# A change to a kernel

A Trainium2 kernel in Tile. Each change is traced through the code before it is run; then its result is given, and at the end why.

## The inputs

From the reference program:

~~~python
D_MODEL = 1024
BATCH = 1
SEQ = 2048
DEPTH = 1
DEC_BATCH = 8
DEC_SEQ = 4
PAST_LEN = 16384
PAGE_SIZE = 128
MIX_WIDTH = D_MODEL
DN_WIDTH = MIX_WIDTH // 2
DN_HEADS = 4
DN_HEAD_DIM = DN_WIDTH // DN_HEADS
GLA_WIDTH = MIX_WIDTH - DN_WIDTH
GLA_HEADS = 4
GLA_HEAD_DIM = GLA_WIDTH // GLA_HEADS
GLA_GATE_RANK = 16
GLA_GATE_NORM = 16.0
CONV_WIDTH = 4
DN_CHUNK = 64
GLA_CHUNK = 16
D_FF = 4 * D_MODEL
EPS = 1e-6
IN_SIZES = (3 * DN_WIDTH, DN_WIDTH, DN_HEADS, DN_HEADS, GLA_WIDTH, GLA_WIDTH, GLA_WIDTH, GLA_WIDTH, GLA_GATE_RANK)
IN_COLS = 3 * DN_WIDTH + DN_WIDTH + 2 * DN_HEADS + 4 * GLA_WIDTH + GLA_GATE_RANK
kernel_name = "hymba_gdn_gla_adaln_step"
_drawn_inputs = setup_inputs
def setup_inputs(seed: int = 0) -> dict:
    key = jax.random.key(seed)
    ks = jax.random.split(key, 24)
    nrm = jax.random.normal
    dt = jnp.exp(jax.random.uniform(ks[10], (DEPTH, DN_HEADS)) * (math.log(0.1) - math.log(0.001)) + math.log(0.001))
    return {
        "x_prompt": nrm(ks[0], (BATCH, SEQ, D_MODEL), jnp.float32),
        "x_sample": nrm(ks[1], (DEC_BATCH, DEC_SEQ, D_MODEL), jnp.float32),
        "state_dn_conv": nrm(ks[2], (DEPTH, DEC_BATCH, CONV_WIDTH - 1, 3 * DN_WIDTH), jnp.float32),
        "state_dn": 0.5 * nrm(ks[3], (DEPTH, DEC_BATCH, DN_HEADS, DN_HEAD_DIM, DN_HEAD_DIM), jnp.float32),
        "state_gla": 0.5 * nrm(ks[4], (DEPTH, DEC_BATCH, GLA_HEADS, GLA_HEAD_DIM, GLA_HEAD_DIM), jnp.float32),
        "c_prompt": nrm(ks[5], (BATCH, D_MODEL), jnp.float32),
        "c_sample": nrm(ks[6], (DEC_BATCH, D_MODEL), jnp.float32),
        "w_ada": 0.5 * D_MODEL ** -0.5 * nrm(ks[7], (DEPTH, D_MODEL, 6 * D_MODEL), jnp.float32),
        "b_ada": 0.01 * nrm(ks[8], (DEPTH, 6 * D_MODEL), jnp.float32),
        "w_norm1": 1.0 + 0.02 * nrm(ks[9], (DEPTH, D_MODEL), jnp.float32),
        "w_in": D_MODEL ** -0.5 * nrm(ks[11], (DEPTH, D_MODEL, IN_COLS), jnp.float32),
        "w_conv": CONV_WIDTH ** -0.5 * nrm(ks[12], (DEPTH, CONV_WIDTH, 3 * DN_WIDTH), jnp.float32),
        "dn_a_log": jnp.log(jax.random.uniform(ks[13], (DEPTH, DN_HEADS), jnp.float32, 1.0, 16.0)),
        "dn_dt_bias": dt + jnp.log(-jnp.expm1(-dt)),
        "w_dn_norm": 1.0 + 0.02 * nrm(ks[14], (DEPTH, DN_HEAD_DIM), jnp.float32),
        "w_gla_g2": GLA_GATE_RANK ** -0.5 * nrm(ks[15], (DEPTH, GLA_GATE_RANK, GLA_WIDTH), jnp.float32),
        "b_gla_g": 0.1 * nrm(ks[16], (DEPTH, GLA_WIDTH), jnp.float32),
        "w_gla_norm": 1.0 + 0.02 * nrm(ks[17], (DEPTH, GLA_HEAD_DIM), jnp.float32),
        "w_o": MIX_WIDTH ** -0.5 * nrm(ks[18], (DEPTH, MIX_WIDTH, D_MODEL), jnp.float32),
        "w_norm2": 1.0 + 0.02 * nrm(ks[19], (DEPTH, D_MODEL), jnp.float32),
        "w_up": D_MODEL ** -0.5 * nrm(ks[20], (DEPTH, D_MODEL, D_FF), jnp.float32),
        "w_down": D_FF ** -0.5 * nrm(ks[21], (DEPTH, D_FF, D_MODEL), jnp.float32),
        "w_norm_f": 1.0 + 0.02 * nrm(ks[22], (D_MODEL,), jnp.float32),
    }
def setup_inputs(seed=0):
    import zlib
    import numpy as np
    out = dict(_drawn_inputs(seed))
    spreads = {}
    factors = {'w_dn_norm': 8.0, 'w_gla_norm': 8.0, 'w_norm2': 6.025, 'w_norm_f': 2.813}
    for name, (base, spread) in spreads.items():
        noise = np.random.default_rng([zlib.crc32(name.encode()), seed]).standard_normal(out[name].shape)
        drawn = base * np.exp(spread * noise) if base else spread * noise
        out[name] = __import__('jax').numpy.asarray(drawn.astype(out[name].dtype))
    for name, factor in factors.items():
        out[name] = (out[name] * factor).astype(out[name].dtype)
    return out
~~~

## The kernel

This version passes the check below. Parts that the changes do not touch are left out, as marked.

~~~python
from contextlib import ExitStack
import numpy as np
import concourse.bass as bass
import concourse.tile as tile
from concourse import mybir
from concourse._compat import with_exitstack
F32 = mybir.dt.float32
F32R = mybir.dt.float32r
BF16 = mybir.dt.bfloat16
I32 = mybir.dt.int32
AF = mybir.ActivationFunctionType
ALU = mybir.AluOpType
ADD, SUB, MUL, MAX, MIN = ALU.add, ALU.subtract, ALU.mult, ALU.max, ALU.min
P = 128
D = 1024
NG = 4
# ... lines 17 to 19 left out
OFF = [32, 0, 0, 0]
TG = [544, 512, 512, 512]
BLK = [[(0, 272), (272, 544)], [(0, 512)], [(0, 512)], [(0, 512)]]
NC32 = {}
NCB = {}
def _consts():
# ... lines 26 to 33 left out
    tri_s = np.zeros((P, 32)); tri_s[:32] = same & (j[:, None] <= j[None, :])
    same_s = np.zeros((P, 32)); same_s[:32] = same
    seq_s = np.zeros((P, 8)); seq_s[:32] = (j[:, None] // 4 == np.arange(8)[None, :])
    mas = np.zeros((P, 32)); mas[:32] = np.where(same & (j[:, None] <= j[None, :]), 0.0, -1e30)
# ... lines 38 to 52 stand in the diff
    b["reset"] = r
    def pack(d, at):
# ... lines 55 to 58 left out
        return np.concatenate(list(d.values()), axis=1).astype(np.float32)
    return pack(f, NC32), pack(b, NCB)
CF, CB = _consts()
@with_exitstack
def tile_trunk(ctx: ExitStack, tc: tile.TileContext, a: dict):
    nc = tc.nc
    V, S, G, T, Y = nc.vector, nc.scalar, nc.gpsimd, nc.tensor, nc.sync
    const = ctx.enter_context(tc.tile_pool(name="const", bufs=1))
    wp = ctx.enter_context(tc.tile_pool(name="wp", bufs=2))
    dp = ctx.enter_context(tc.tile_pool(name="dp", bufs=2, space=bass.MemoryType.DRAM))
    pp = ctx.enter_context(tc.tile_pool(name="pp", bufs=1, space=bass.MemoryType.PSUM))
    def gps():
        return pp.tile([P, 512], F32, name="gps", bufs=2)
    def mps():
        return pp.tile([P, 512], F32, name="mps", bufs=3)
    def cps():
        return pp.tile([P, 512], F32, name="cps", bufs=3)
    hp = ctx.enter_context(tc.tile_pool(name="hp", bufs=4))
    stage = ctx.enter_context(ExitStack())
# ... lines 78 to 99 stand in the diff
        o, n = NC32[k]
        return cf[:, o:o + n]
    def cbf(k):
# ... lines 103 to 109 stand in the diff
        t = const.tile(shape, F32, name=name)
        Y.dma_start(out=t, in_=a[name])
# ... lines 112 to 117 stand in the diff
    bg = load("b_gla", [P, 4])
    cst = load("st_conv", [P, 12, 8, 3])
    def sigm(x):
        V.tensor_scalar(out=x, in0=x, scalar1=1e18, scalar2=None, op0=MIN)
# ... lines 122 to 153 stand in the diff
        G.tensor_tensor(out=lo, in0=raw[:, 0:n], in1=hi.bitcast(F32), op=SUB)
        return hi.rearrange("p (k c) -> p k c", k=nk), lo.rearrange("p (k c) -> p k c", k=nk)
    def prod(ps, w, x, ks, xs):
        n = len(ks)
# ... lines 158 to 161 left out
    def proj(g, blk, h):
        w = split(a["w_in"][blk])
        out = []
        for c0, c1 in BLK[g]:
            ps = gps()
# ... lines 167 to 178 stand in the diff
        S.activation(out=r, in_=v, func=AF.Ln)
        S.activation(out=r, in_=r, func=AF.Exp, scale=-0.5)
# ... lines 181 to 190 stand in the diff
        rsqrt(rb[:, 0:tg], acc[:, 0:tg])
        return rb
    a1 = const.tile([P, 8, 9], F32, name="a1")
    a2 = const.tile([P, 8, 9], F32, name="a2")
# ... lines 195 to 250 stand in the diff
        vs = sms = None
        if g == 0:
# ... lines 253 to 265 stand in the diff
                    T.matmul(ps, lhsT=h[hh][:, 4 * q + kk, c0:c0 + P], rhs=w[:, kk, :],
                             start=(kk == 0 and i == 0), stop=(kk == 3 and i == 2))
            vd, sd = (vs, sms[:, 0:nsm]) if n < 0 else (v[:, n, :], sm[:, n, 0:nsm])
# ... lines 269 to 275 stand in the diff
    post, late = [], []
    def flush():
        now = late[:]
        late.clear()
        for f in now:
            f()
    def step(gemm, after=None):
        now = post[:]
        post.clear()
        gemm()
        flush()
        for f in now:
            f()
        if after:
            post.append(after)
    oscr = dp.tile([8, P, 2080], F32, name="oscr", bufs=1)
    zscr = dp.tile([8, P, 2080], F32, name="zscr", bufs=1)
    GC = [0, 544, 1056, 1568]
    def gate(g, ct, h, blk):
        for ps, c0, c1 in proj(g, blk, h):
# ... lines 296 to 300 left out
    def head_out(pso, r, sc, dst, dn, alloc=None):
        nt = sc.shape[-1]
        small = r < P
        on = sp.tile([32, 1, P], F32, name="rrs", bufs=1) if small else sp.tile([P, 4, P], F32, name="on", bufs=1)
        V.tensor_tensor(out=on[0:r, 0:nt], in0=pso, in1=sc.unsqueeze(2).broadcast_to([r, nt, P]), op=MUL)
        def rest():
# ... lines 307 to 320 left out
        V.tensor_scalar(out=t, in0=src, scalar1=mul, scalar2=add, op0=MUL, op1=ADD)
# ... lines 322 to 326 left out
    Y.dma_start(out=wg2, in_=a["w_g2"])
    G.memset(g2s.bitcast(F32), 0.0)
    V.tensor_copy(out=g2s[0:16], in_=wg2)
    V.tensor_copy(out=g2s[32:48], in_=wg2)
    V.tensor_tensor(out=g2s[64:80], in0=wg2, in1=g2s[0:16].bitcast(F32), op=SUB)
# ... lines 332 to 336 left out
        off = OFF[g]
        todo = [(sm, 4, P, off)] + ([(sms, 1, 32, 0)] if g == 0 else [])
        for src, nt, r, c in todo:
# ... lines 340 to 347 left out
    N4 = "p (n s) -> p n s"
    def gla_pre(g, hd):
        off, tg = OFF[g], TG[g]
        B = sp.tile([P, 544], F32, name="gB", bufs=1)
        for c0, c1 in BLK[g]:
# ... lines 353 to 360 left out
        V.tensor_tensor_scan(out=B[:, 0:tg], data0=cbf("reset")[:, 32 - off:32 - off + tg], data1=B[:, 0:tg],
                             initial=0.0, op0=MUL, op1=ADD)
# ... lines 363 to 367 left out
        V.tensor_tensor(out=arg.rearrange(B3, s=32), in0=Bb, in1=Bm.unsqueeze(2).broadcast_to([P, 16, 32]), op=SUB)
        Kd = sp.tile([P, 512], F32, name="gK")
        S.activation(out=Kd, in_=arg, func=AF.Exp, scale=-1.0 / 16)
        Qm = sp.tile([P, 512], F32, name="gQ")
        S.activation(out=Qm, in_=arg, func=AF.Exp, scale=1.0 / 16)
# ... lines 373 to 381 left out
        V.tensor_tensor(out=el.rearrange("p (n i) -> p n i", i=4), in0=Bl.unsqueeze(2).broadcast_to([P, 4, 4]), in1=Bm4, op=SUB)
        S.activation(out=ex, in_=ex, func=AF.Exp, scale=1.0 / 16)
        S.activation(out=el, in_=el, func=AF.Exp, scale=1.0 / 16)
        S.activation(out=eq, in_=Bm, func=AF.Exp, scale=1.0 / 16)
        S.activation(out=eb, in_=Bl, func=AF.Exp, scale=1.0 / 16)
# ... lines 387 to 391 left out
    def gla_k(g, hd, h, pre):
        off, Kd, kqs = OFF[g], pre[0], pre[6]
        for ps, c0, c1 in proj(g, (hd // 2) * 6 + hd % 2, h):
            l = max(c0, off)
            V.tensor_tensor(out=Kd[:, l - off:c1 - off], in0=Kd[:, l - off:c1 - off], in1=ps[:, l - c0:], op=MUL)
            if c0 < off:
                S.copy(out=kqs[:, 0], in_=ps[:, 0:32])
    def gla_q(g, hd, h, pre):
        off, Qm, kqs = OFF[g], pre[1], pre[6]
        for ps, c0, c1 in proj(g, (hd // 2) * 6 + 2 + hd % 2, h):
# ... lines 402 to 406 left out
    def gla_mix(g, hd, pre, v, vs):
        off = OFF[g]
# ... lines 409 to 411 left out
        V.tensor_tensor(out=kl.rearrange(B3, s=32), in0=Kd.rearrange(B3, s=32),
                        in1=el.unsqueeze(2).broadcast_to([P, 16, 32]), op=MUL)
        V.tensor_tensor(out=qd.rearrange(B3, s=32), in0=Qm.rearrange(B3, s=32),
                        in1=eq.unsqueeze(2).broadcast_to([P, 16, 32]), op=MUL)
# ... lines 416 to 424 left out
        ps = mps()
# ... lines 426 to 428 left out
        S.copy(out=kd, in_=ps.rearrange(N4, s=P))
# ... lines 430 to 441 left out
            o += I
        for I in range(4):
# ... lines 444 to 450 stand in the diff
            St = Sg[hd]
            if St is not None:
                T.matmul(po[:, n, :], lhsT=qd[:, n * P:(n + 1) * P], rhs=St, start=True, stop=False)
            T.matmul(po[:, n, :], lhsT=at[:, n, :], rhs=vv, start=(St is None), stop=True)
# ... lines 455 to 474 left out
        V.tensor_tensor(out=km, in0=kd.unsqueeze(1).broadcast_to([32, 8, P]),
                        in1=c32("seq_s")[0:32].unsqueeze(2).broadcast_to([32, 8, P]), op=MUL)
        V.tensor_tensor(out=S0, in0=S0, in1=dec.unsqueeze(2).broadcast_to([P, 8, P]), op=MUL)
# ... lines 478 to 482 left out
        Y.dma_start(out=out_ap, in_=S0)
    def gla_sample(hd, kqs, Bs, vv):
        b4 = "p (b s) -> p b s"
        qs = sp.tile([P, 32], F32, name="qs", bufs=1)
        ks = sp.tile([P, 32], F32, name="ks", bufs=1)
        S.activation(out=qs, in_=Bs, func=AF.Exp, scale=1.0 / 16)
        S.activation(out=ks, in_=Bs, func=AF.Exp, scale=-1.0 / 16)
        V.scalar_tensor_tensor(out=qs, in0=qs, scalar=SCALE, in1=kqs[:, 1], op0=MUL, op1=MUL)
        V.tensor_tensor(out=ks, in0=ks, in1=kqs[:, 0], op=MUL)
# ... lines 492 to 494 left out
        V.tensor_tensor(out=kl.rearrange(b4, s=4), in0=B4[:, :, 3:4].broadcast_to([P, 8, 4]), in1=B4, op=SUB)
        S.activation(out=kl, in_=kl, func=AF.Exp, scale=1.0 / 16)
        V.tensor_tensor(out=kl, in0=kl, in1=kqs[:, 0], op=MUL)
        S.activation(out=db, in_=B4[:, :, 3], func=AF.Exp, scale=1.0 / 16)
        S0, km = sample_tile(hd)
        Y.dma_start(out=S0, in_=a["st_gla"][:, hd])
        ps = cps()
# ... lines 502 to 504 left out
        V.tensor_copy(out=oi, in_=ps[:, 0:32])
        ps = cps()
        T.matmul(ps[0:32, 0:32], lhsT=ks, rhs=qs, start=True, stop=True)
        T.transpose(out=ps[0:32, P:2 * P], in_=kl, identity=ident)
        at = sp.tile([32, 32], F32, name="ats", bufs=1)
        V.tensor_tensor(out=at, in0=ps[0:32, 0:32], in1=c32("tri_s")[0:32], op=MUL)
        kd = sp.tile([32, P], F32, name="kds", bufs=1)
        V.tensor_copy(out=kd, in_=ps[0:32, P:2 * P])
        po = cps()[0:32, 0:P]
        T.matmul(po, lhsT=at, rhs=vv, start=True, stop=False)
        T.matmul(po, lhsT=oi, rhs=ident, start=False, stop=True)
# ... lines 516 to 519 left out
        head_out(po.unsqueeze(1), 32, ro[0:32, 0:1], oscr[4 + hd, :, 0:32], 1, cps)
        state_update(hd, S0, km, kd, vv, db, a["o_gla_s"][hd])
    negA = const.tile([P, 4], F32, name="negA")
# ... lines 523 to 530 stand in the diff
        av = src[:, :, 0:4].rearrange("p n h -> p h n")
        bv = src[:, :, 4:8].rearrange("p n h -> p h n")
        V.tensor_tensor(out=x, in0=av, in1=dnp[0:r, 4:8].unsqueeze(2).broadcast_to([r, 4, nt]), op=ADD)
        S.activation(out=e, in_=x, func=AF.Abs)
        S.activation(out=e, in_=e, func=AF.Exp, scale=-1.0)
        S.activation(out=e, in_=e, func=AF.Ln, bias=1.0)
        V.scalar_tensor_tensor(out=e, in0=x, scalar=0.0, in1=e, op0=MAX, op1=ADD)
        V.tensor_tensor(out=gd, in0=e, in1=negA[0:r].unsqueeze(2).broadcast_to([r, 4, nt]), op=MUL)
        S.activation(out=be, in_=bv, func=AF.Exp, scale=-1.0)
# ... lines 540 to 555 stand in the diff
        Gc = sp.tile([P, 16], F32, name="Gc")
        S.activation(out=eG, in_=ps[:, 0:16], func=AF.Exp)
        S.activation(out=eL, in_=pl[:, 0:16], func=AF.Exp)
# ... lines 559 to 570 stand in the diff
        if g == 0:
            gs = sp.tile([32, 4], F32, name="gs", bufs=1)
            bs = sp.tile([32, 4], F32, name="bs", bufs=1)
            dn_gates(sms.unsqueeze(1), 32, 1, gs.unsqueeze(2), bs.unsqueeze(2))
# ... lines 575 to 592 left out
            for hd in range(4):
                rb = sp.tile([P, P], F32, name="rb")
# ... lines 595 to 610 left out
    def conv(g, ct, blocks, dst):
        off, tg = OFF[g], TG[g]
        raw = sp.tile([P, 515], F32, name="craw", bufs=1)
        xs = None
        for ps, c0, c1 in blocks:
            if c0 < off:
                xs = sp.tile([P, 8, 7], F32, name="xs")
# ... lines 618 to 625 left out
        V.tensor_copy(out=halo[1][:, ct, :], in_=raw[:, 512:515])
        cp = dst[:, off:tg]
        V.tensor_scalar(out=cp, in0=raw[:, 0:512], scalar1=wconv[:, ct, 0:1], scalar2=None, op0=MUL)
# ... lines 629 to 637 left out
        e = sp.tile([P, 544], F32, name="ce", bufs=1)
        S.activation(out=e[:, 0:tg], in_=dst[:, 0:tg], func=AF.Exp, scale=-1.0)
        sigm(e[:, 0:tg])
        V.tensor_tensor(out=dst[:, 0:tg], in0=dst[:, 0:tg], in1=e[:, 0:tg], op=MUL)
    def bc4(x, hd, n=P):
# ... lines 643 to 650 stand in the diff
        return e.rearrange(N4, s=P)
    def dn_gm(hd):
        gm = sp.tile([P, 4, P], BF16, name="gm", bufs=1)
        G.tensor_tensor(out=gm[0:96], in0=sel[0:96, hd].unsqueeze(2).broadcast_to([96, 4, P]),
# ... lines 655 to 658 left out
    def dn_k(g, hd, d):
        off, tg = OFF[g], TG[g]
        kT = d["kT"][:, hd]
        gm = dn_gm(hd)
        ex = decay_mat(hd, gm, "mb")
        ps = mps()
# ... lines 665 to 671 left out
        V.tensor_tensor(out=d["kd"][:, hd], in0=pv, in1=bc4(d["kc"], hd), op=MUL)
        rsq(d["rk"][:, s4], d["sk"][:, s4], 1.0, EPS, P)
        V.tensor_tensor(out=d["c1"][:, s4], in0=d["be"][:, s4], in1=d["rk"][:, s4], op=MUL)
        V.scalar_tensor_tensor(out=d["nc"][:, s4], in0=d["c1"][:, s4], scalar=-1.0, in1=d["rk"][:, s4], op0=MUL, op1=MUL)
        V.tensor_tensor(out=d["c2"][:, s4], in0=d["nc"][:, s4], in1=d["eG"][:, s4], op=MUL)
        V.tensor_tensor(out=ex, in0=ex, in1=bc4(d["nc"], hd), op=MUL)
# ... lines 678 to 681 left out
        V.tensor_tensor(out=d["NL"][hd // 2][:, (hd % 2) * 4:(hd % 2) * 4 + 4, :], in0=pk, in1=ex, op=MUL)
    def dn_inverse(d):
# ... lines 684 to 689 left out
        Y.dma_start(out=Lb, in_=scr.rearrange("m b i j -> (m b) i j"))
        Tb = mp.tile([P, 4, 4, P], F32, name="Um")[0:64, 0:2].rearrange("p a b (c j) -> p (a b c) j", j=32)
        tb = sp.tile([64, 256], F32, name="tb", bufs=1)
        V.tensor_copy(out=Tb, in_=Lb)
# ... lines 694 to 700 left out
        Y.dma_start(out=scr2.rearrange("m b i j -> (m b) i j"), in_=Tb)
        Um_ = mp.tile([P, 4, 4, P], F32, name="Um")
        d["Um"] = Um_
        for hd in range(4):
            Tm = sp.tile([P, 4, P], F32, name="t2", bufs=3)
# ... lines 706 to 712 left out
            lo, up = [slice(q + 32, q + 64) for q in (0, 64)], [slice(q, q + 32) for q in (0, 64)]
# ... lines 714 to 717 left out
            yt = sp.tile([P, 4, P], F32, name="t2", bufs=3)
            for x, y in zip(up, lo):
                S.copy(out=yt[x, :, y], in_=ps[x, :, y])
            p1 = cps().rearrange(N4, s=P)
# ... lines 722 to 731 left out
            yt = sp.tile([P, 4, P], F32, name="t2", bufs=3)
# ... lines 733 to 740 left out
    def dn_q(g, hd, d):
        off, tg = OFF[g], TG[g]
        kT, qT = d["kT"][:, hd], d["qT", hd]
        s4 = slice(hd * 4, hd * 4 + 4)
# ... lines 745 to 751 stand in the diff
        pq = mps().rearrange(N4, s=P)
        for n in range(4):
            cc = slice(off + n * P, off + (n + 1) * P)
            T.matmul(pq[:, n, :], lhsT=kT[:, cc], rhs=qT[:, cc], start=True, stop=True)
        V.tensor_tensor(out=d["at"][:, hd], in0=pq, in1=ex, op=MUL)
        ps = mps()
        for n in range(4):
            T.transpose(out=ps[:, n * P:(n + 1) * P], in_=qT[:, off + n * P:off + (n + 1) * P], identity=ident)
        row_sumsq(ps.rearrange(N4, s=P), P, 4, d["sq"][:, s4])
# ... lines 761 to 766 left out
    def dn_v(g, hd, d):
        off, tg = OFF[g], TG[g]
        vT = d["vT", hd]
        ps = mps()
        for n in range(4):
            T.transpose(out=ps[:, n * P:(n + 1) * P], in_=vT[:, off + n * P:off + (n + 1) * P], identity=ident)
        V.tensor_tensor(out=d["vt"][:, hd], in0=ps.rearrange(N4, s=P), in1=bc4(d["c1"], hd), op=MUL)
        if g == 0:
            V.tensor_copy(out=d["qv"][:, hd, 1], in_=vT[:, 0:32])
    def dn_chain(g, d):
# ... lines 777 to 783 stand in the diff
                St = Sd[hd]
                cc = slice(c0, c0 + P)
                if St is not None:
                    ps = cps()[:, 0:P]
                    T.matmul(ps, lhsT=d["kT"][:, hd, cc], rhs=St, start=True, stop=True)
                    r = sp.tile([P, P], F32, name="rr", bufs=3)
                    V.scalar_tensor_tensor(out=r, in0=ps, scalar=c2[:, i:i + 1], in1=d["vt"][:, hd, n, :], op0=MUL, op1=ADD)
                else:
                    r = d["vt"][:, hd, n, :]
                ps = cps()[:, 0:P]
# ... lines 794 to 800 stand in the diff
                    T.matmul(po[:, hd, :], lhsT=d["qd"][:, hd, n * P:(n + 1) * P], rhs=St, start=False, stop=True)
                if St is None:
                    Sd[hd] = const.tile([P, P], F32, name="Sd%d" % hd)
# ... lines 804 to 819 left out
    def dn_sample(hd, kT, qT, vT, d):
# ... lines 821 to 823 left out
        Y.dma_start(out=S0, in_=a["st_dn"][:, hd])
        ps = cps()
# ... lines 826 to 834 left out
        V.tensor_tensor(out=cc[:, 0:1], in0=d["bs"][:, hd:hd + 1], in1=rk[:, 0:1], op=MUL)
        V.scalar_tensor_tensor(out=cc[:, 1:2], in0=cc[:, 0:1], scalar=-1.0, in1=rk[:, 0:1], op0=MUL, op1=MUL)
# ... lines 837 to 872 left out
        po = cps()[0:32, 0:P]
# ... lines 874 to 883 left out
    def prep_o(g, to, tz, hl=None, ks=range(8)):
        tg = TG[g]
        hi, lo = hl or [hp.tile([P, 8, 544], F32R, name="hb") for _ in range(2)]
        for k in ks:
            o = sp.tile([P, 544], F32, name=to)
            z = sp.tile([P, 544], F32, name=tz)
            Y.dma_start(out=o[:, 0:tg], in_=oscr[k, :, GC[g]:GC[g] + tg])
            Y.dma_start(out=z[:, 0:tg], in_=zscr[k, :, GC[g]:GC[g] + tg])
            V.tensor_tensor(out=o[:, 0:tg], in0=o[:, 0:tg], in1=z[:, 0:tg], op=MUL)
            S.copy(out=hi[:, k, 0:tg], in_=o[:, 0:tg])
            V.tensor_tensor(out=lo[:, k, 0:tg], in0=o[:, 0:tg], in1=hi[:, k, 0:tg].bitcast(F32), op=SUB)
        return hi, lo
    tasks = []
# ... lines 897 to 910 stand in the diff
            if g:
                ts.append(ts_tiles(g))
                for q in range(2):
                    proj_ts(g, 1, h, ts[1], q)
# ... lines 915 to 923 left out
        def next_pre(hd):
            if hd < 3:
                pre[hd + 1] = gla_pre(g, hd + 1)
        def mix(hd):
            gla_mix(g, hd, pre[hd], ts[hd // 2][0], ts[hd // 2][2])
            if hd == 0 and g < NG - 1:
# ... lines 930 to 938 stand in the diff
        d["kT"] = t[:, 0:2176].rearrange("p (h t) -> p h t", h=4)
        d["kd"] = t[:, 2176:4224].rearrange("p (h n t) -> p h n t", h=4, n=4)
        d["NL"] = [mp.tile([P, 8, P], F32, name="NL", bufs=2) for _ in range(2)]
# ... lines 942 to 951 left out
        for hd in range(4):
            step(lambda: gate(g, hd, h, 12 + (hd // 2) * 8 + 6 + hd % 2))
        step(ts_second, first_pre)
        d["vt"] = mp.tile([P, 4, 4, P], F32, name="vt")
# ... lines 956 to 962 stand in the diff
                    Y.dma_start(out=a["o_conv_s"], in_=cso)
                    for i in range(4):
                        tasks.append(lambda i=i: dn_sample(i, d["qv"][:, i, 2], d["qv"][:, i, 0], d["qv"][:, i, 1], d))
            step(lambda: gla_q(g, hd, h, pre[hd]), lambda hd=hd: next_pre(hd))
# ... lines 967 to 980 left out
    mp = ctx.enter_context(tc.tile_pool(name="mp2", bufs=1))
# ... lines 982 to 986 left out
    UX, UA = ["x%d" % i for i in range(8)], ["a%d" % i for i in range(8)]
    def gated_add(out, ps, gv, x, c0, c1, off):
        lo = max(c0, off)
# ... lines 990 to 996 left out
    def out_proj(g, oh, ol, xk):
        tg = TG[g]
        acc = sp.tile([P, 544], F32, name="cv")
        for k in range(8):
            w = split(a["w_o"][k])
            xr = sp.tile([P, 544], F32, name="xr")
            Y.dma_start(out=xr[:, 0:tg], in_=a["xT0"][:, k, :] if g == 0 else a["xT"][g - 1, :, k, :])
            for c0, c1 in BLK[g]:
                ps = bps()[:, 0:c1 - c0]
                prod(ps, w, (lambda q: oh[:, q, c0:c1], lambda q: ol[:, q, c0:c1]), range(8), range(8))
                gated_add(xk(k), ps, 16 + k, xr, c0, c1, OFF[g])
            if k == 0:
                flush()
            sq_add(acc[:, 0:tg], k, xk(k))
# ... lines 1011 to 1017 stand in the diff
            t = sp.tile([P, 544], F32, name="xr")
            V.scalar_tensor_tensor(out=t[:, off:tg], in0=xk(k)[:, off:tg], scalar=a2[:, k, 0:1], in1=rb[:, off:tg],
# ... lines 1020 to 1033 left out
    def up(w, g, hh, ah, f):
        for c0, c1 in BLK[g]:
# ... lines 1036 to 1038 left out
            S.activation(out=r, in_=ps, func=AF.Relu)
            S.activation(out=r, in_=r, func=AF.Square)
# ... lines 1041 to 1059 stand in the diff
        x1 = [[mp.tile([P, 2, 544], F32, name=t) for t in (UX, UA)[half][4 * i:4 * i + 4]] for i in range(2)]
        xs = [lambda k, x=x1[i], n=TG[gs[i]]: x[k // 2][:, k % 2, 0:n] for i in range(2)]
        if half == 0:
            o_next[1] = prep_o(1, "xo", "zo")
        hh = []
        for i, g in enumerate(gs):
            acc = out_proj(g, *o_next[i], xs[i])
            hh.append(None)
            late.append(lambda i=i, g=g, acc=acc: hh.__setitem__(i, norm2(g, acc, xs[i])))
        for ch in range(8):
            ah = [[mp.tile([P, 2, 544], F32R, name=t) for t in (UA, UX)[half][4 * i:4 * i + 4]] for i in range(2)]
            for its in (((0,), (1,)) if ch == 0 else ((0, 1),)):
                for f in range(4):
                    w = split(a["w_up"][ch * 4 + f])
                    for i in its:
                        up(w, gs[i], hh[i], ah[i], f)
                    flush()
            if ch < 7:
                for dq in range(4):
# ... lines 1079 to 1103 stand in the diff
    return np.ascontiguousarray(w.reshape(k // P, P, n // P, P).transpose(2, 1, 0, 3)).reshape(n // P, P, (k // P) * P)
def _layout(x):
    f = {}
    xp, xs = x["x_prompt"][0], x["x_sample"].reshape(32, D)
# ... lines 1108 to 1168 left out
~~~

## The check

Each version is built for the chip and then run in the instruction-level simulator with its race detector on. The run must end, and the outputs must be finite and agree with the reference within bounds. A version can fail by a data race, a semaphore race, a deadlock, NaN or inf, wrong values, a read of memory that it has not written, or a refusal by the build. The simulator fills memory that was never written with NaN and refuses most reads of bytes that still belong to an earlier tile. Tile gives a tile its slot at its first write; tiles of one tag take their slots in the order in which the code first writes them, while other ready work may be reordered; a deadlock over slots is found when the kernel is built. The race detector takes semaphore waits and drains, with what follows from them, as order. Queue order serves between TensorE's matmuls and transposes, except in the row-tile case below; on another engine it does not order a compute instruction's write after an earlier compute instruction's read, whatever the distance. It also counts as data races, when nothing orders them, two engines on one PSUM bank and 32-partition quadrant, reads included; two matmuls from different row tiles of one tiling mode into one bank and quadrant; and two Pool instructions in which different Q7 cores both read or both write the same 16 partitions, the cores being counted from each operand's start partition. A wait on an engine's compute instruction covers its earlier compute instructions. Most reads of SBUF or PSUM bytes last written under another tensor's name are refused, padding included.

## Change 1, to the kernel above

~~~diff
--- before.py
+++ after.py
@@ -38,15 +38,17 @@
     mbs = np.zeros((P, 32)); mbs[:32] = np.where(same & (j[:, None] > j[None, :]), 0.0, 1e30)
     f["tri_s"], f["same_s"], f["seq_s"], f["mas"], f["mbs"] = tri_s, same_s, seq_s, mas, mbs
     f["id32"] = np.tile(np.eye(32), (4, 1))
+    cum = (i[:, None] % 32 < 16) * 1.0
+    f["cum"], f["rest"], f["mrest"] = cum, 1.0 - cum, cum - 1.0
     b = {}
     b["identb"] = np.eye(P)
-    b["onesb"] = np.ones((P, P))
     b["ma"] = np.where(i[:, None] <= i[None, :], 0.0, -1e30)
     b["mb"] = np.where(i[:, None] > i[None, :], 0.0, 1e30)
     e = np.zeros((P, 16))
     for k in (0, 32, 64):
-        e[k:k + 16] = np.eye(16)
+        e[k:k + 32] = np.tile(np.eye(16), (2, 1))
     b["sel"] = e
+    b["cumb"] = np.repeat(i[:, None] % 32 < 16, P, 1) * 1.0
     r = np.ones((P, 544))
     r[:, 0:32:4] = 0.0
     r[:, 32::128] = 0.0
@@ -78,22 +80,21 @@
     mp = stage.enter_context(tc.tile_pool(name="mp", bufs=1))
     sp = stage.enter_context(tc.tile_pool(name="sp", bufs=2))
     S.preload_act_table_set("natural_log_exp_and_others")
-    cT = sp.tile([P, 512], F32, name="on", bufs=1)[:, 0:256].rearrange("p (k c) -> p k c", k=8)
-    Y.dma_start(out=cT, in_=a["cT"])
-    cf = const.tile([P, CF.shape[1]], F32, name="cf")
-    Y.dma_start(out=cf, in_=a["cf"])
     def ada_load(cb, wt):
         for hf in range(2):
             Y.dma_start(out=wt[hf], in_=a["w_ada"][hf * 512:hf * 512 + 512, cb * 512:cb * 512 + 512].rearrange("(k p) c -> p k c", p=P))
     xq0 = [mp.tile([P, 4, 512], F32, name=t) for t in ("vt", "Um")]
     wt0 = [hp.tile([P, 8, 544], F32, name="hb").rearrange("p k t -> p (k t)") for _ in range(2)]
     wt0 = [[w[:, i * 2048:i * 2048 + 2048].rearrange("p (k c) -> p k c", k=4) for i in range(2)] for w in wt0]
-    ada_load(0, wt0[0])
     for q in range(2):
         Y.dma_start(out=xq0[q], in_=a["xT0"][:, 4 * q:4 * q + 4, 32:544])
     xs0 = sp.tile([P, 512], F32, name="t2", bufs=3)[:, 0:256].rearrange("p (k t) -> p k t", k=8)
     Y.dma_start(out=xs0, in_=a["xT0"][:, :, 0:32])
-    ada_load(2, wt0[1])
+    cT = sp.tile([P, 512], F32, name="on", bufs=1)[:, 0:256].rearrange("p (k c) -> p k c", k=8)
+    Y.dma_start(out=cT, in_=a["cT"])
+    cf = const.tile([P, CF.shape[1]], F32, name="cf")
+    Y.dma_start(out=cf, in_=a["cf"])
+    ada_load(0, wt0[0])
     cb = const.tile([P, CB.shape[1]], BF16, name="cb")
     G.dma_start(out=cb, in_=a["cb"])
     def c32(k):
@@ -103,7 +104,7 @@
         o, n = NCB[k]
         return cb[:, o:o + n]
     ident, ones, triu = c32("ident"), c32("ones"), c32("triu")
-    identb, onesb = cbf("identb"), cbf("onesb")
+    identb = cbf("identb")
     sel = cbf("sel").rearrange("p (h n) -> p h n", h=4)
     tmask = triu.bitcast(I32)
     def load(name, shape):
@@ -112,6 +113,10 @@
         return t
     bada = load("b_ada", [P, 48])
     wn = load("w_norms", [P, 3, 8])
+    raw0 = [wp.tile([P, 1088], F32, name="raw") for _ in range(2)]
+    Y.dma_start(out=raw0[0][:, 0:1056], in_=a["w_ts0"][0])
+    ada_load(2, wt0[1])
+    Y.dma_start(out=raw0[1], in_=a["w_ts1"][0])
     wconv = load("w_conv", [P, 12, 4])
     dnp = load("dn_par", [P, 8])
     whn = load("w_hn", [P, 2])
@@ -122,32 +127,33 @@
         S.activation(out=x, in_=x, func=AF.Ln, bias=1.0)
         S.activation(out=x, in_=x, func=AF.Exp, scale=-1.0)
     cs = const.tile([P, 8, 32], F32, name="cs")
-    S.activation(out=cs, in_=cT, func=AF.Exp, scale=-1.0)
-    sigm(cs)
-    V.tensor_tensor(out=cs, in0=cs, in1=cT, op=MUL)
     modT = const.tile([P, 48, 9], F32, name="modT")
-    def ada(cb, wt, loaded=False):
-        ps = cps()
-        if not loaded:
-            ada_load(cb, wt)
-        for hf in range(2):
-            for j in range(4):
-                T.matmul(ps[32 * j:32 * j + 32, :], lhsT=cs[:, 4 * hf + j, :], rhs=wt[hf][:, j, :], start=(hf == 0), stop=(hf == 1))
+    def ada_sum(ps, wt, hf):
+        for j in range(4):
+            T.matmul(ps[32 * j:32 * j + 32, :], lhsT=cs[:, 4 * hf + j, :], rhs=wt[hf][:, j, :], start=(hf == 0), stop=(hf == 1))
+    def ada_end(cb, ps, copy):
         ms = sp.tile([P, 512], F32, name="t2", bufs=3)
-        V.tensor_copy(out=ms, in_=ps)
+        copy(out=ms, in_=ps)
         pt = cps()
         for j in range(4):
             T.matmul(pt[:, 32 * j:32 * j + 32], lhsT=ms[:, j * P:(j + 1) * P], rhs=c32("id32"), start=True, stop=True)
         V.tensor_tensor(out=modT[:, 4 * cb:4 * cb + 4, :], in0=pt[:, 0:128].rearrange("p (j r) -> p j r", j=4)[:, :, 0:9],
                         in1=bada[:, 4 * cb:4 * cb + 4].unsqueeze(2).broadcast_to([P, 4, 9]), op=ADD)
+    def ada(cb, wt):
+        ps = cps()
+        ada_load(cb, wt)
+        for hf in range(2):
+            ada_sum(ps, wt, hf)
+        ada_end(cb, ps, V.tensor_copy)
     def mid_tiles():
         return [mp.tile([P, 4, 512], F32, name=t) for t in ("vt", "Um")]
     def mod_scale(t, v0, k, f0, f1):
         V.scalar_tensor_tensor(out=t[:, f0:f1, :], in0=modT[:, v0 + f0:v0 + f1, :], scalar=1.0,
                                in1=wn[:, k, f0:f1].unsqueeze(2).broadcast_to([P, f1 - f0, 9]), op0=ADD, op1=MUL)
-    def split(src, n=1024, nk=8):
-        raw = wp.tile([P, 1088], F32, name="raw")
-        Y.dma_start(out=raw[:, 0:n], in_=src)
+    def split(src, n=1024, nk=8, raw=None):
+        if raw is None:
+            raw = wp.tile([P, 1088], F32, name="raw")
+            Y.dma_start(out=raw[:, 0:n], in_=src)
         hi = wp.tile([P, 1088], F32R, name="wh")[:, 0:n]
         lo = wp.tile([P, 1088], F32R, name="wl")[:, 0:n]
         S.copy(out=hi, in_=raw[:, 0:n])
@@ -167,12 +173,12 @@
             prod(ps[:, 0:c1 - c0], w, (lambda k: h[0][:, k, c0:c1], lambda k: h[1][:, k, c0:c1]), range(8), range(8))
             out.append((ps[:, 0:c1 - c0], c0, c1))
         return out
-    def sq_add(acc, k, x):
+    def sq_add(acc, k, x, tmp="ce"):
         n = acc.shape[-1]
         if k == 0:
             S.activation(out=acc, in_=x, func=AF.Square)
         else:
-            e = sp.tile([P, 544], F32, name="ce", bufs=1)[:, 0:n]
+            e = (sp.tile([P, 512], F32, name="e", bufs=3) if tmp == "e" else sp.tile([P, 544], F32, name="ce", bufs=1))[:, 0:n]
             S.activation(out=e, in_=x, func=AF.Square)
             V.tensor_tensor(out=acc, in0=acc, in1=e, op=ADD)
     def rsqrt(r, v):
@@ -181,10 +187,10 @@
         V.scalar_tensor_tensor(out=v, in0=v, scalar=-0.5, in1=r, op0=MUL, op1=MUL)
         V.tensor_tensor(out=v, in0=v, in1=r, op=MUL)
         V.scalar_tensor_tensor(out=r, in0=v, scalar=1.5, in1=r, op0=ADD, op1=MUL)
-    def sq_end(g, acc):
-        tg = TG[g]
-        rb = sp.tile([P, 544], F32, name="cv")
-        for c0, c1 in BLK[g]:
+    def sq_end(blks, acc, to="cv"):
+        tg = blks[-1][1]
+        rb = sp.tile([P, 544], F32, name=to)
+        for c0, c1 in blks:
             ps = mps()[:, 0:c1 - c0]
             T.matmul(ps, lhsT=ones, rhs=acc[:, c0:c1], start=True, stop=True)
             V.tensor_scalar(out=acc[:, c0:c1], in0=ps, scalar1=1.0 / D, scalar2=EPS, op0=MUL, op1=ADD)
@@ -195,56 +201,94 @@
     def prep_x(g):
         off, tg = OFF[g], TG[g]
         if g == 0:
-            ada(0, wt0[0], True)
             xq = xq0
         else:
             xq = mid_tiles()
             for q in range(2):
                 Y.dma_start(out=xq[q], in_=a["xT"][g - 1, :, 4 * q:4 * q + 4, :])
         acc = sp.tile([P, 544], F32, name="cv")
+        for k in range(8):
+            sq_add(acc[:, off:tg], k, xq[k // 4][:, k % 4, :], "ce" if g else "e")
         if g == 0:
             e = sp.tile([P, 512], F32, name="t2", bufs=3)[:, 0:256].rearrange("p (k t) -> p k t", k=8)
             S.activation(out=e, in_=xs0, func=AF.Square)
             for n in (4, 2):
                 V.tensor_tensor(out=e[:, 0:n, :], in0=e[:, 0:n, :], in1=e[:, n:2 * n, :], op=ADD)
             V.tensor_tensor(out=acc[:, 0:32], in0=e[:, 0, :], in1=e[:, 1, :], op=ADD)
-        for k in range(8):
-            sq_add(acc[:, off:tg], k, xq[k // 4][:, k % 4, :])
         return xq, acc
-    ts_w = []
-    def prep_h(g, xq, acc):
-        off, tg = OFF[g], TG[g]
+    def first_k(k, x, hi, lo):
+        if k % 4 == 1:
+            S.activation(out=x, in_=x, func=AF.Identity, scale=a1[:, k, 0:1], bias=modT[:, k, 0:1])
+        else:
+            V.tensor_scalar(out=x, in0=x, scalar1=a1[:, k, 0:1], scalar2=modT[:, k, 0:1], op0=MUL, op1=ADD)
+        S.copy(out=hi[:, k, 32:544], in_=x)
+        V.tensor_tensor(out=lo[:, k, 32:544], in0=x, in1=hi[:, k, 32:544].bitcast(F32), op=SUB)
+    def first_samples(ks, hi, lo):
+        x4 = xs0[:, ks, :].rearrange("p k (b t) -> p k b t", b=8)
+        G.tensor_tensor(out=x4, in0=x4, in1=a1[:, ks, 1:9].unsqueeze(3).broadcast_to([P, 4, 8, 4]), op=MUL)
+        G.tensor_tensor(out=x4, in0=x4, in1=modT[:, ks, 1:9].unsqueeze(3).broadcast_to([P, 4, 8, 4]), op=ADD)
+        S.copy(out=hi[:, ks, 0:32], in_=xs0[:, ks, :])
+        G.tensor_tensor(out=lo[:, ks, 0:32], in0=xs0[:, ks, :], in1=hi[:, ks, 0:32].bitcast(F32), op=SUB)
+    def first_group(ts):
         hi = hp.tile([P, 8, 544], F32R, name="hb")
         lo = hp.tile([P, 8, 544], F32R, name="hb")
-        if g == 0:
-            ada(2, wt0[1], True)
-        rb = sq_end(g, acc)
-        for q in range(2):
-            ks = slice(4 * q, 4 * q + 4)
-            if g == 0:
-                if q:
-                    ada_load(1, wt0[0])
-                    ada_load(3, wt0[1])
-                    for i in range(2):
-                        ts_w.append(split(a["w_ts%d" % i][0], 1056 + 32 * i, 4))
-                    ada(1, wt0[0], True)
-                    ada(3, wt0[1], True)
-                mod_scale(a1, 8, 0, 4 * q, 4 * q + 4)
-                xt = sp.tile([P, 512], F32, name="t2", bufs=3)
-                xv = xt[:, 0:128].rearrange("p (k t) -> p k t", k=4)
-                x4 = xt[:, 0:128].rearrange("p (k b t) -> p k b t", k=4, b=8)
-                V.tensor_tensor(out=xv, in0=xs0[:, ks, :], in1=rb[:, 0:32].unsqueeze(1).broadcast_to([P, 4, 32]), op=MUL)
-                V.tensor_tensor(out=x4, in0=x4, in1=a1[:, ks, 1:9].unsqueeze(3).broadcast_to([P, 4, 8, 4]), op=MUL)
-                V.tensor_tensor(out=x4, in0=x4, in1=modT[:, ks, 1:9].unsqueeze(3).broadcast_to([P, 4, 8, 4]), op=ADD)
-                V.tensor_copy(out=hi[:, ks, 0:32], in_=xv)
-                V.tensor_tensor(out=lo[:, ks, 0:32], in0=xv, in1=hi[:, ks, 0:32].bitcast(F32), op=SUB)
-            for k in range(4 * q, 4 * q + 4):
-                xt = sp.tile([P, 512], F32, name="t2", bufs=3)
-                V.scalar_tensor_tensor(out=xt, in0=xq[q][:, k % 4, :], scalar=a1[:, k, 0:1], in1=rb[:, off:tg], op0=MUL, op1=MUL)
-                S.activation(out=hi[:, k, off:tg], in_=xt, func=AF.Identity, bias=modT[:, k, 0:1])
-                V.scalar_tensor_tensor(out=lo[:, k, off:tg], in0=xt, scalar=modT[:, k, 0:1],
-                                       in1=hi[:, k, off:tg].bitcast(F32), op0=ADD, op1=SUB)
-        return hi, lo
+        xq, acc = prep_x(0)
+        S.activation(out=cs, in_=cT, func=AF.Exp, scale=-1.0)
+        sigm(cs)
+        V.tensor_tensor(out=cs, in0=cs, in1=cT, op=MUL)
+        rb = sq_end(BLK[0], acc)
+        V.tensor_tensor(out=xs0, in0=xs0, in1=rb[:, 0:32].unsqueeze(1).broadcast_to([P, 8, 32]), op=MUL)
+        for k in range(8):
+            x = xq[k // 4][:, k % 4, :]
+            V.tensor_tensor(out=x, in0=x, in1=rb[:, 32:544], op=MUL)
+            if k == 3:
+                ps = cps()
+                for hf in range(2):
+                    ada_sum(ps, wt0[0], hf)
+                ada_end(0, ps, S.copy)
+        w = [split(None, 1056, 4, raw0[0])]
+        ps = cps()
+        for hf in range(2):
+            ada_sum(ps, wt0[1], hf)
+        ada_end(2, ps, S.copy)
+        ada_load(1, wt0[0])
+        ada_load(3, wt0[1])
+        mod_scale(a1, 8, 0, 0, 4)
+        for k in range(4):
+            first_k(k, xq[0][:, k, :], hi, lo)
+        first_samples(slice(0, 4), hi, lo)
+        w.append(split(None, 1088, 4, raw0[1]))
+        h = [hi, lo]
+        p1, p3 = cps(), cps()
+        for i in range(2):
+            for n in (0, 1, 2, 3, -1):
+                proj_ts(0, i, h, ts[i], 0, w[i], [n])
+                if i == 0 and n == 1:
+                    ada_sum(p1, wt0[0], 0)
+                elif i == 0 and n == 2:
+                    ada_sum(p1, wt0[0], 1)
+                elif i == 0 and n == 3:
+                    ada_sum(p3, wt0[1], 0)
+                elif i == 0 and n < 0:
+                    ada_end(1, p1, S.copy)
+                    ada_sum(p3, wt0[1], 1)
+                elif i and n == 0:
+                    ada_end(3, p3, S.copy)
+                    mod_scale(a1, 8, 0, 4, 8)
+                elif i and n in (1, 2):
+                    for k in (2 + 2 * n, 3 + 2 * n):
+                        first_k(k, xq[1][:, k - 4, :], hi, lo)
+                elif i and n == 3:
+                    first_samples(slice(4, 8), hi, lo)
+        return h
+    def prep_h(g, xq, rb, hi, lo):
+        tg = TG[g]
+        for k in range(8):
+            xt = sp.tile([P, 512], F32, name="t2", bufs=3)
+            V.scalar_tensor_tensor(out=xt, in0=xq[k // 4][:, k % 4, :], scalar=a1[:, k, 0:1], in1=rb[:, 0:tg], op0=MUL, op1=MUL)
+            S.activation(out=hi[:, k, 0:tg], in_=xt, func=AF.Identity, bias=modT[:, k, 0:1])
+            V.scalar_tensor_tensor(out=lo[:, k, 0:tg], in0=xt, scalar=modT[:, k, 0:1],
+                                   in1=hi[:, k, 0:tg].bitcast(F32), op0=ADD, op1=SUB)
     def ts_tiles(g):
         v = mp.tile([P, 4, 256], F32, name="v", bufs=2)
         sm = sp.tile([P, 4, 16], F32, name="gsm")
@@ -253,13 +297,13 @@
             vs = sp.tile([32, 256], F32, name="vs")
             sms = sp.tile([32, 16], F32, name="gsms")
         return v, sm, vs, sms
-    def proj_ts(g, which, h, dst, q):
+    def proj_ts(g, which, h, dst, q, w=None, ns=None):
         nsm = 8 if which == 0 else 16
         nco = 256 + nsm
         v, sm, vs, sms = dst
-        wh, wl = ts_w.pop(0) if ts_w else split(a["w_ts%d" % which][q], 4 * nco, 4)
-        for n in ([-1] if g == 0 else []) + list(range(4)):
-            ps = gps()[:, 0:nco]
+        wh, wl = w or split(a["w_ts%d" % which][q], 4 * nco, 4)
+        for n in ns or ([-1] if g == 0 else []) + list(range(4)):
+            ps = (gps if n % 2 else mps)()[:, 0:nco]
             c0 = 0 if n < 0 else OFF[g] + n * P
             for kk in range(4):
                 for i, (hh, w) in enumerate(((0, wh), (0, wl), (1, wh))):
@@ -269,7 +313,7 @@
             pv, pd = (ps[0:32, 0:256], ps[0:32, 256:nco]) if n < 0 else (ps[:, 0:256], ps[:, 256:nco])
             if q == 0:
                 S.copy(out=vd, in_=pv)
-                V.tensor_copy(out=sd, in_=pd)
+                S.copy(out=sd, in_=pd)
             else:
                 V.tensor_tensor(out=vd, in0=vd, in1=pv, op=ADD)
                 V.tensor_tensor(out=sd, in0=sd, in1=pd, op=ADD)
@@ -444,7 +488,7 @@
             i0, i1 = 32 * I, 32 * I + 32
             V.copy_predicated(out=at[0:i1, :, i0:i1], mask=tmask[0:i1, i0:i1].unsqueeze(1).broadcast_to([i1, 4, 32]),
                               data=pa[0:i1, :, i0:i1])
-        po = mps().rearrange(N4, s=P)
+        po = cps().rearrange(N4, s=P)
         hh = hd % 2
         for n in range(4):
             vv = v[:, n, hh * P:(hh + 1) * P]
@@ -523,8 +567,7 @@
     S.activation(out=negA, in_=dnp[:, 0:4], func=AF.Exp)
     V.tensor_scalar(out=negA, in0=negA, scalar1=-1.0, scalar2=None, op0=MUL)
     G3 = const.tile([P, P], BF16, name="G3")
-    G.memset(G3, 0.0)
-    G3n = const.tile([P, P], BF16, name="G3n")
+    G3l = const.tile([P, P], BF16, name="G3l")
     def dn_gates(src, r, nt, gd, be):
         x = sp.tile([P, 4, 4], F32, name="gx")[0:r, :, 0:nt]
         e = sp.tile([P, 4, 4], F32, name="ge")[0:r, :, 0:nt]
@@ -540,16 +583,18 @@
         V.tensor_scalar(out=be, in0=be, scalar1=1.0, scalar2=None, op0=ADD)
         V.reciprocal(out=be, in_=be)
     def dn_decay(g, d, sm, sms):
-        gd = sp.tile([P, 4, 4], F32, name="gd")
+        gd2 = sp.tile([P, 8, 4], F32, name="gd")
+        gd = gd2[:, 0:4]
         be = sp.tile([P, 4, 4], F32, name="be")
         dn_gates(sm, P, 4, gd, be)
+        V.tensor_copy(out=gd2[:, 4:8], in_=gd)
         g2 = gd.rearrange("p h n -> p (h n)")
         ps = mps()
         T.matmul(ps[:, 0:16], lhsT=triu, rhs=g2, start=True, stop=True)
         pl = mps()
         T.matmul(pl[:, 0:16], lhsT=ones, rhs=g2, start=True, stop=True)
         pr_ = mps()
-        T.matmul(pr_[0:16, 0:P], lhsT=g2, rhs=triu, start=True, stop=True)
+        T.matmul(pr_[0:32, 0:P], lhsT=gd2.rearrange("p h n -> p (h n)"), rhs=triu, start=True, stop=True)
         eG = sp.tile([P, 16], F32, name="eG")
         eL = sp.tile([P, 16], F32, name="eL")
         kc = sp.tile([P, 16], F32, name="kc")
@@ -559,12 +604,13 @@
         V.tensor_copy(out=Gc, in_=ps[:, 0:16])
         V.tensor_tensor(out=kc, in0=pl[:, 0:16], in1=Gc, op=SUB)
         S.activation(out=kc, in_=kc, func=AF.Exp)
-        r1 = sp.tile([16, P], F32, name="gr1", bufs=1)
-        V.tensor_copy(out=G3[0:16], in_=pr_[0:16, 0:P])
-        V.tensor_tensor(out=r1, in0=pr_[0:16, 0:P], in1=G3[0:16], op=SUB)
-        V.tensor_copy(out=G3[32:48], in_=r1)
-        V.tensor_tensor(out=G3[64:80], in0=r1, in1=G3[32:48], op=SUB)
-        V.tensor_scalar(out=G3n, in0=G3, scalar1=-1.0, scalar2=None, op0=MUL)
+        r1 = sp.tile([32, P], F32, name="gr1", bufs=1)
+        V.tensor_copy(out=G3[0:32], in_=pr_[0:32, 0:P])
+        V.tensor_tensor(out=r1, in0=pr_[0:32, 0:P], in1=G3[0:32], op=SUB)
+        V.tensor_copy(out=G3[32:64], in_=r1)
+        V.tensor_tensor(out=G3[64:96], in0=r1, in1=G3[32:64], op=SUB)
+        V.tensor_scalar(out=G3l[0:96], in0=G3[0:96], scalar1=c32("mrest")[0:96], scalar2=c32("cum")[0:96], op0=MUL, op1=ADD)
+        V.tensor_scalar(out=G3[0:96], in0=G3[0:96], scalar1=c32("cum")[0:96], scalar2=c32("rest")[0:96], op0=MUL, op1=ADD)
         d.update(be=be.rearrange("p h n -> p (h n)"), eG=eG, eL=eL, kc=kc)
         for k in ("rk", "c1", "nc", "c2", "s2", "sk", "sq"):
             d[k] = sp.tile([P, 16], F32, name="d" + k)
@@ -643,8 +689,7 @@
         return x[:, hd * 4:hd * 4 + 4].unsqueeze(2).broadcast_to([P, 4, n])
     def decay_mat(hd, gm, mk):
         ps = mps()
-        T.matmul(ps, lhsT=onesb[0:96], rhs=gm[0:96], start=True, stop=False)
-        T.matmul(ps, lhsT=G3n[0:96], rhs=sel[0:96, hd].unsqueeze(2).broadcast_to([96, 4, P]), start=False, stop=False)
+        T.matmul(ps, lhsT=G3l[0:96], rhs=gm[0:96], start=True, stop=False)
         T.matmul(ps, lhsT=identb, rhs=cbf(mk).unsqueeze(1).broadcast_to([P, 4, P]), start=False, stop=True)
         e = sp.tile([P, 512], F32, name="e", bufs=3)
         S.activation(out=e, in_=ps, func=AF.Exp, scale=1.0 if mk == "ma" else -1.0)
@@ -745,7 +790,7 @@
         gm = dn_gm(hd)
         ex = decay_mat(hd, gm, "ma")
         ps = mps()
-        T.matmul(ps, lhsT=onesb[0:96], rhs=gm[0:96], start=True, stop=True)
+        T.matmul(ps, lhsT=cbf("cumb")[0:96], rhs=gm[0:96], start=True, stop=True)
         qd = d["qd"][:, hd]
         S.activation(out=qd, in_=ps, func=AF.Exp)
         V.tensor_tensor(out=qd, in0=qd, in1=qT[:, off:tg], op=MUL)
@@ -777,7 +822,7 @@
         off = OFF[g]
         eL, c2, s2 = d["eL"], d["c2"], d["s2"]
         for n in range(4):
-            po = cps().rearrange(N4, s=P)
+            po = mps().rearrange(N4, s=P)
             c0 = off + n * P
             for hd in range(4):
                 i = hd * 4 + n
@@ -794,7 +839,7 @@
                 T.matmul(ps, lhsT=d["Um"][:, hd, n, :], rhs=r, start=True, stop=True)
                 u = sp.tile([P, P], F32, name="uu", bufs=3)
                 S.copy(out=u, in_=ps)
-                ps = cps()[:, 0:P]
+                ps = mps()[:, 0:P]
                 T.matmul(ps, lhsT=d["kd"][:, hd, n, :], rhs=u, start=True, stop=True)
                 T.matmul(po[:, hd, :], lhsT=d["at"][:, hd, n, :], rhs=u, start=True, stop=(St is None))
                 if St is not None:
@@ -897,14 +942,17 @@
     def task():
         if tasks:
             tasks.pop(0)()
-    nxt = [prep_h(0, *prep_x(0))]
-    ts_all = {}
+    nxt = []
+    MANUAL = {mybir.EngineType.PE, mybir.EngineType.DVE, mybir.EngineType.Activation}
     def group(g):
-        h = nxt[0]
         d, pre = {}, {}
         ts = [ts_tiles(g) for _ in range(2 if g == 0 else 1)]
+        if g == 0:
+            with tc.manual_schedule(engines=MANUAL):
+                nxt.append(first_group(ts))
+        h = nxt[0]
         def ts_first():
-            for q in range(2):
+            for q in range(0 if g else 1, 2):
                 for i in range(len(ts)):
                     proj_ts(g, i, h, ts[i], q)
         def ts_second():
@@ -930,9 +978,15 @@
                 task()
                 nxt.append(prep_x(g + 1))
             elif hd == 1:
-                nxt[0] = prep_h(g + 1, *nxt.pop()) if g < NG - 1 else prep_o(0, "cv", "cv")
-                task()
-            else:
+                hl = [hp.tile([P, 8, 544], F32R, name="hb") for _ in range(2)]
+                if g < NG - 1:
+                    xq, acc = nxt.pop()
+                    rb = sq_end(BLK[g + 1], acc)
+                    pre["h"] = lambda: prep_h(g + 1, xq, rb, *hl)
+                else:
+                    pre["h"] = lambda: prep_o(0, "cv", "cv", hl)
+                nxt[0] = hl
+            elif hd == 3:
                 task()
         step(ts_first, decays)
         t = hp.tile([P, 8, 544], F32, name="hb").rearrange("p k t -> p (k t)")
@@ -956,7 +1010,7 @@
         for hd in range(4):
             step(lambda: dn_vproj(g, hd, h, d), lambda hd=hd: dn_v(g, hd, d))
         for hd in range(4):
-            step(lambda: gla_k(g, hd, h, pre[hd]))
+            step(lambda: gla_k(g, hd, h, pre[hd]), pre["h"] if hd == 3 else None)
             if hd == 0:
                 dn_chain(g, d)
                 if g == 0:
@@ -1011,7 +1065,7 @@
         return acc
     def norm2(g, acc, xk):
         off, tg = OFF[g], TG[g]
-        rb = sq_end(g, acc)
+        rb = sq_end(BLK[g], acc)
         hi = hp.tile([P, 8, 544], F32R, name="hb")
         lo = hp.tile([P, 8, 544], F32R, name="hb")
         for k in range(8):
@@ -1041,19 +1095,22 @@
             hi = ah[f // 2][:, f % 2, c0:c1]
             V.tensor_copy(out=hi, in_=r)
             V.tensor_tensor(out=ah[2 + f // 2][:, f % 2, c0:c1], in0=r, in1=hi.bitcast(F32), op=SUB)
-    def down(w, g, ah, dd, k, xk):
-        for c0, c1 in BLK[g]:
+    def down(w, g, ah, dd, k, xk, blks):
+        for c0, c1 in blks:
             ps = bps()[:, 0:c1 - c0]
             prod(ps, w, (lambda f: ah[f // 2][:, f % 2, c0:c1], lambda f: ah[2 + f // 2][:, f % 2, c0:c1]),
                  range(dd * 4, dd * 4 + 4), range(4))
             gated_add(xk(k), ps, 40 + k, xk(k), c0, c1, OFF[g])
-    def last_norm(g, acc, xk):
-        tg = TG[g]
-        rb = sq_end(g, acc)
+    def last_norm(g, acc, xk, c0, c1):
+        rb = sq_end(BLK[g] if c1 - c0 == TG[g] else [(0, c1 - c0)], acc, "xr")
         for k in range(8):
-            t = xk(k)
-            V.scalar_tensor_tensor(out=t, in0=t, scalar=wn[:, 2, k:k + 1], in1=rb[:, 0:tg], op0=MUL, op1=MUL)
-            Y.dma_start(out=a["o_y"][k, :, GC[g]:GC[g] + tg], in_=t)
+            t = xk(k)[:, c0:c1]
+            if g == NG - 1 and k in (1, 4, 6):
+                S.activation(out=t, in_=t, func=AF.Copy, scale=wn[:, 2, k:k + 1])
+                G.tensor_tensor(out=t, in0=t, in1=rb[:, 0:c1 - c0], op=MUL)
+            else:
+                V.scalar_tensor_tensor(out=t, in0=t, scalar=wn[:, 2, k:k + 1], in1=rb[:, 0:c1 - c0], op0=MUL, op1=MUL)
+            Y.dma_start(out=a["o_y"][k, :, GC[g] + c0:GC[g] + c1], in_=t)
     o_next = [h, None]
     for half in range(2):
         gs = (0, 1) if half == 0 else (2, 3)
@@ -1079,25 +1136,28 @@
                     w = split(a["w_down"][ch, dq])
                     for dd in range(2):
                         for i, g in enumerate(gs):
-                            down(w, g, ah[i], dd, dq * 2 + dd, xs[i])
+                            down(w, g, ah[i], dd, dq * 2 + dd, xs[i], BLK[g])
         if half == 0:
             o_next = []
         for i, g in enumerate(gs):
-            tg = TG[g]
-            acc = sp.tile([P, 544], F32, name="cv")
+            blks = [(0, 256), (256, 512)] if g == NG - 1 else BLK[g]
+            cuts = blks if g == NG - 1 else [(0, TG[g])]
+            accs = [sp.tile([P, 544], F32, name="cv") for _ in cuts]
             if half == 0:
                 o_next.append([hp.tile([P, 8, 544], F32R, name="hb") for _ in range(2)])
             for dq in range(4):
                 w = split(a["w_down"][7, dq])
                 for dd in range(2):
                     k = dq * 2 + dd
-                    down(w, g, ah[i], dd, k, xs[i])
+                    down(w, g, ah[i], dd, k, xs[i], blks)
                     if k == 0:
                         flush()
-                    sq_add(acc[:, 0:tg], k, xs[i](k))
+                    for acc, (c0, c1) in zip(accs, cuts):
+                        sq_add(acc[:, 0:c1 - c0], k, xs[i](k)[:, c0:c1], "e" if g else "ce")
                     if half == 0:
                         prep_o(2 + i, "xo", "zo", o_next[i], [k])
-            late.append(lambda g=g, acc=acc, x=xs[i]: last_norm(g, acc, x))
+            for acc, (c0, c1) in zip(accs, cuts):
+                late.append(lambda g=g, acc=acc, x=xs[i], c0=c0, c1=c1: last_norm(g, acc, x, c0, c1))
     flush()
 def _blocks(w):
     k, n = w.shape
~~~

### Trace

1. Hunks in order.
- Constants: `cum`, `rest`, `mrest`, `cumb` added, `onesb` removed, `sel` doubled to 32 rows per block.
- Prologue DMAs reordered; `raw0` takes both slots of tag "raw".
- `ada` split into `ada_sum`/`ada_end`; the `cs` computation moves; `split` takes `raw`.
- `sq_add` may use tag "e" (bufs 3); `sq_end` takes blocks and a tag.
- New `first_group`: in-place work on `xq0`/`xs0`, tags "hb" (4 slots), "cps" (3), "t2" (3), "wh"/"wl" (2).
- `proj_ts`: odd n uses gps, even n mps; `sd` copied on ScalarE.
- `gla_mix`: `po` to cps.
- `G3` memset dropped, `G3l` new, `decay_mat` loses a matmul, `dn_q` uses `cumb`.
- `dn_chain`: `po` and one `ps` to mps.
- `group`: manual schedule; `hl` allocated early, `pre["h"]` run later; two `task()` calls dropped.
- `down`, `last_norm`: column cuts, GpSimd share.

2. Tag "hb" in the prologue. `wt0` takes slots 0, 1 at `ada_load(0)`, `ada_load(2)`; `hi`, `lo` take 2, 3 at `first_k`. Four of four. `wt0` is last read by `ada_sum(p3, wt0[1], 1)`, which frees a slot for `t` in `group`.

3. Tag "raw". `raw0[0]` is written `[0:1056]` and read by `split(None, 1056, 4, raw0[0])`; `raw0[1]` is written whole, 1088, and read at 1088. Widths: 4·(256+8)=1056, 4·(256+16)=1088. The next "raw" tile belongs to `ts_first`, after both splits. `wh`/`wl` hold w[0], w[1] in their two slots.

4. Tag "cps" in `first_group`. Does `p1, p3 = cps(), cps()` starve `ada_end`? `ada_end(0)`: ps, pt, both released. `ada_end(2)` likewise. `p1` is first written at (i=0, n=1), `p3` at (0, 3), `pt` of `ada_end(1)` at (0, -1), after the `S.copy` has read out `p1`: two live at a time, three slots. `pt` of `ada_end(3)` at (1, 0) takes p1's slot, freed by the `S.copy` of `ada_end(1)`. `proj_ts` uses gps and mps, so the open groups on p1 and p3 keep their banks' written-bits.

5. Tags "t2", "cv". `xs0` holds one "t2" slot until the last `first_samples`; `e` and each `ms` rotate over the other two and are read out at once. `acc` and `rb` fill "cv"; `rb` is last read in the k loop.

6. Values in `first_group`. `prep_x(0)` squares `xq0` and `xs0` before the in-place multiply by `rb`. `mod_scale(a1, 8, 0, 0, 4)` needs `modT[8:12]` (cb 2) and `first_k` needs `modT[0:4]` (cb 0): both written. k=4..7 need cb 1 and cb 3, finished at (0, -1) and (1, 0); `first_k` runs for n=1 → k 4, 5 and n=2 → k 6, 7. With q=0 `proj_ts` reads only `h[:, 0:4]`, written earlier. `range(0 if g else 1, 2)` gives group 0 only q=1. `x·rb·a1 + shift` equals the old formula. `first_samples` runs three Pool instructions on operands that all start at partition 0, so each Q7 core keeps its own 16 partitions.

7. `proj_ts` in a manual order. `ns=[0]` is a non-empty list, so `ns or` keeps it. n=-1: `-1 % 2` is 1, gps. Both copies at q=0 are on ScalarE, one engine per bank. `w` is rebound in the inner loop only after `wh, wl` are taken. Scheduling inside `tc.manual_schedule` is not printed; every slot wait in steps 2 to 5 depends only on instructions earlier in code order.

8. Decay algebra. `gd2` repeats the 16 gates, so `pr_` rows 0:16 and 16:32 are equal; call them G. Per 32-row block, after the two `tensor_scalar` lines: rows with cum=1 give `G3l`=0·G+1=1, `G3`=G; rows with cum=0 give `G3l`=−G, `G3`=0+1=1. `G3l` is computed first, from the unmasked `G3`. `gm` = `sel`·`G3`: upper rows sel·G[j], lower rows sel. `G3l`ᵀ·`gm` = G[j] − G[i], summed over the three bf16 pieces, as the two old matmuls gave. `cumb` selects the upper rows, giving G[j] for `qd`. The second operand of `gm` is left out (lines 655 to 658).

9. `G3` without memset. Rows 0:32, 32:64, 64:96 are all written, and the printed readers stop at 96. In `in0=r1, in1=G3[32:64]` the two SBUF inputs start in quadrants 0 and 1, which the Trainium skill, "VectorE: DVE Perf Modes", says the compiler back end refuses (NCC_IBIR297). The old line `in0=r1, in1=G3[32:48]` has the same start partitions, 0 and 32, and this build accepted it; only the count grows from 16 to 32, one full quadrant each. The two fp32 pointer scalars share a dtype and start at partition 0 with `in0`.

10. `dn_chain` PSUM. Old: `po` plus three `ps` on cps. New: mps holds `po` and the kd product, leaving one spare; cps holds two. Order matters: `ps = mps()` is first written by the kd matmul, `po` next, each in its own bank. For n+1 the new `po` fits beside the old one and one `ps`, whose reader (left out) is the state update. Is a `gps`-to-mps tile held across the chain? `proj` keeps gps only. `gla_mix`: `po` on cps, `ps`/`pa` on mps, lower pressure on mps; an open cps holder there is not visible in the printed lines.

11. "hb" in `group`. At `mix(1)` the `hl` tiles are only named; slots come at first write in `pre["h"]`. Live then: `h` (2), `t` (1), so `hi` gets the fourth and `lo` must wait, as the old `prep_h` at `mix(1)` also had to. `pre["h"]` is posted by the `gla_k` step of hd=3 and runs after the gemm of the following step, `gla_q(3)`, the last printed reader of `h`. Is `pre["h"]` set in time? `mix(1)` is called in left-out lines 967 to 980; the indentation of `step(lambda: gla_q` places these inside the hd loop, and `next_pre` lags one step, consistent with `mix(1)` before hd=3. The exact call is left out.

12. "cv" lifetime. `rb` now holds a "cv" slot from `mix(1)` to `prep_h`; `acc` is released in `sq_end`. One slot remains for any `dn_sample` or `gla_pre` use. Tasks for g=0: four appended in the printed lines; `task()` at hd=0 and hd=3 are printed, two old calls are dropped. Remaining tasks run at later `task()` calls, in groups 1 and 2 if none is hidden; they read `d["qv"]` of group 0 through the closure. If those tiles share a one-slot tag with group 1, a slot cycle could form; their allocation (lines 595 to 610) is left out.

13. Tail. For g=3 two `accs` take both "cv" slots. For g=2, `acc` is still live until `flush()` at k=0 of g=3. The `flush()` precedes `sq_add` in code, so `last_norm(2)` releases it; its `rb` is on tag "xr", not "cv". Last cuts: `c1-c0`=256≠512 gives blocks `[(0,256)]`; two `rb` on "xr", two slots. In this `sq_add`, tag "e", 512 wide, is used only for g≥1, width ≤512; g=0 (544) uses "ce". The Copy with a pointer scale and the GpSimd multiply touch SBUF only; whether the builder takes a pointer scale on Copy the Trainium skill does not say beyond allowing scale pointers on ACTIVATE. Space growth: 12 B in `cf`, 64 B in `gd`, `cumb` replaces `onesb`.

14. Weighing. No printed line leads to a certain fault. The riskiest new access is the pair of open cps tiles in `first_group`, closed by `ada_end(1, p1, S.copy)` coming before `ada_end(3, ...)`. Possible faults rank as a slot deadlock from the deferred tasks or `hl` (steps 11, 12), then a build refusal. The forecast is a pass.

Verdict before the run: it passes the check (chance of passing: 62 in 100).

### Result

The version passed the check.

## Why change 1 passed

A near version read memory that it had not written, or went out of bounds:

~~~text
RuntimeError: Attempt to read data for psum tensor cps_264 (id: 7) accessed memory that's potentially conflicting with
  - cps_197 (line 77, id: 3)
  - cps_233 (line 77, id: 6)
~~~

From that version to this one:

~~~diff
--- before.py
+++ after.py
@@ -270,14 +270,14 @@
                 elif i == 0 and n == 3:
                     ada_sum(p3, wt0[1], 0)
-                elif i == 0:
+                elif i == 0 and n < 0:
                     ada_end(1, p1, S.copy)
                     ada_sum(p3, wt0[1], 1)
-                elif n == 0:
+                elif i and n == 0:
                     ada_end(3, p3, S.copy)
                     mod_scale(a1, 8, 0, 4, 8)
-                elif n > 0 and n < 3:
+                elif i and n in (1, 2):
                     for k in (2 + 2 * n, 3 + 2 * n):
                         first_k(k, xq[1][:, k - 4, :], hi, lo)
-                elif n == 3:
+                elif i and n == 3:
                     first_samples(slice(4, 8), hi, lo)
         return h
~~~

The tightest place is the `elif` chain in `first_group`, where `p1, p3 = cps(), cps()` stay open across `proj_ts` trips on a tag of three slots. `ada_end(1, p1, S.copy)` must come after both `ada_sum(p1, ...)` calls, at (i=0, n=1) and (0, 2). The guard `elif i == 0 and n < 0:` holds it to the last trip of `(0, 1, 2, 3, -1)`.

The near version had `elif i == 0:`, which also matches the first trip, (0, 0). There `copy(out=ms, in_=ps)` in `ada_end` reads `p1` before any matmul has written it, so the bytes still belong to earlier tiles of tag "cps". The check's own rule refuses that read, and the message shows it: cps_264 conflicts with cps_197 and cps_233. The message does not name the variables; cps_264 is likely `p1`. The same trip would also issue `ada_sum(p3, wt0[1], 1)` with `start` false before p3's first half (not run to that point).

Of the new `i and` guards, the one on `n == 0` matters, because (0, 0) now falls through the first four branches: a bare `elif n == 0:` would read `p3` unwritten (not run). The pass is a simulator result only.

On a chip. No chip run of this version is shown, and a pass in the simulator leaves that open.

The trace in hindsight. The forecast was right. Step 4 decided it: it placed `p1`'s first write at (0, 1), `p3`'s at (0, 3) and `ada_end(1)` at (0, -1). It treated the order as a slot count and never named the `n < 0` guard or trip (0, 0); step 14 likewise. Step 13's "64 B in `gd`" is per slot: 128 B over two slots. Step 11 counts `t` as live at `mix(1)`, but the last printed reads of `t`, through `d["kT"]` and `d["kd"]`, are in `dn_chain`, which comes earlier in code order, so the printed lines do not show that `lo` must wait. Steps 7, 8, 10, 11 and 12 rested on left-out lines or unprinted scheduling. The pass settles, for this check, the deadlock doubts of steps 11 and 12, the quadrant refusal of step 9 and the pointer scale on Copy in step 13.

To carry over. When PSUM accumulations are interleaved into another loop through an `elif` chain on loop indices, run every (i, n) trip in order, including those meant to match nothing, and check that each tile's first write precedes its first read.
